# A change to a kernel

A Trainium2 kernel in raw Bass. Each change is traced through the code before it is run; then its result is given, and at the end why.

## The inputs

From the reference program:

~~~python
D_MODEL = 1024
BATCH = 1
SEQ = 512
DEPTH = 2
MLA_HEADS = 8
MLA_Q_LORA = 256
MLA_KV_LORA = 128
MLA_NOPE = 64
MLA_ROPE = 32
MLA_V = 64
MLA_WIDTH = MLA_HEADS * MLA_V
DIFF_HEADS = 4
DIFF_HEAD_DIM = 64
DIFF_WIDTH = DIFF_HEADS * 2 * DIFF_HEAD_DIM
DIFF_ROT = DIFF_HEAD_DIM // 4
ROPE_THETA = 500000.0
Q_BLOCK = 128
DEEPNORM_ALPHA = (2 * DEPTH) ** 0.25
DEEPNORM_BETA = (8 * DEPTH) ** -0.25
LN_EPS = 1e-5
RMS_EPS = 1e-6
IN_SPLITS = (MLA_Q_LORA, MLA_KV_LORA, MLA_ROPE, MLA_WIDTH,
             DIFF_WIDTH, DIFF_WIDTH, DIFF_WIDTH, DIFF_WIDTH, 2 * D_MODEL)
IN_COLS = sum(IN_SPLITS)
SSM_WIDTH = 512
SSM_GROUP = 16
SSM_GROUPS = SSM_WIDTH // SSM_GROUP
SSM_STATE = 64
LOG_DT_MIN = math.log(1e-3)
LOG_DT_MAX = math.log(1e-1)
ATTN_HEADS = 8
HEAD_DIM = 64
ATTN_WIDTH = ATTN_HEADS * HEAD_DIM
D_FF = 2816
FFN_RES = 0.5
N_SUB = 3
IN_WIDTH = SSM_WIDTH + 3 * ATTN_WIDTH + ATTN_HEADS + 2 * D_MODEL
_drawn_inputs = setup_inputs
def setup_inputs(seed=0):
    out = dict(first_inputs(seed))
    for name, value in second_inputs(seed + 1).items():
        if name != "x":
            out[name + "_2"] = value
    return out
def setup_inputs(seed=0):
    import zlib
    import numpy as np
    out = dict(_drawn_inputs(seed))
    spreads = {}
    factors = {'g_q': 8.0,
     'w_q_up': 3.417,
     'g_kv': 8.0,
     'w_kv_up': 3.075,
     'diff_lambda': 2.829,
     'g_diff': 8.0,
     'w_branch_a': 3.06,
     'b_merge': 8.0,
     'mod_b_2': 2.9,
     'norm_pre_2': 4.306,
     'norm_post_2': 5.621,
     'ssm_a_re_2': 200.0,
     'ssm_a_im_2': 65.64,
     'ssm_log_dt_2': 80.832,
     'ssm_b_re_2': 118.52,
     'ssm_b_im_2': 114.736,
     'ssm_c_re_2': 126.632,
     'ssm_c_im_2': 125.856}
    for name, (base, spread) in spreads.items():
        noise = np.random.default_rng([zlib.crc32(name.encode()), seed]).standard_normal(out[name].shape)
        drawn = base * np.exp(spread * noise) if base else spread * noise
        out[name] = __import__('jax').numpy.asarray(drawn.astype(out[name].dtype))
    for name, factor in factors.items():
        out[name] = (out[name] * factor).astype(out[name].dtype)
    return out
~~~

## The kernel

This version passes the check below. Parts that the changes do not touch are left out, as marked.

~~~python
import math
import numpy as np
import concourse.bass as bass
from concourse import mybir
from contextlib import ExitStack
F32 = mybir.dt.float32
F32R = mybir.dt.float32r
ALU = mybir.AluOpType
ACT = mybir.ActivationFunctionType
AX = mybir.AxisListType
P = 128
D = 1024
T = 512
DEPTH = 2
KT = D // P
TT = T // P
# ... lines 17 to 35 left out
SW, SG, SN, SP_ = 512, 16, 16, 64
NG = SW // SG
# ... lines 38 to 45 left out
CH = 8
NC = T // CH
# ... lines 48 to 85 left out
        own.hi_done, own.lo_done, own.used = sem("w_hi_done"), sem("w_lo_done"), sem("w_used")
# ... lines 87 to 90 left out
        self.ring = ring.signals(self.sem)
# ... lines 92 to 114 left out
    nc.tensor.matmul(out, wl, xh, start=start, stop=False)
    nc.tensor.matmul(out, wh, xl, start=False, stop=False)
    return nc.tensor.matmul(out, wh, xh, start=False, stop=stop)
# ... lines 118 to 120 left out
def values(nc, pe, ring, b0, xh, xl, out, after=None):
# ... lines 122 to 142 left out
        last = nc.tensor.matmul(out[r, 0:P], weight, x[:, g * P:(g + 1) * P], start=start, stop=stop)
# ... lines 144 to 147 left out
        last = nc.tensor.matmul(out[:, g * P:(g + 1) * P], one_row, r, start=True, stop=True)
# ... lines 149 to 151 left out
        last = nc.tensor.matmul(out[:, t * P:(t + 1) * P], r[:, t:t + 1].broadcast_to([P, P]), ident, start=True, stop=True)
    return last
def first_block(nc, block, mem, consts, own, prev, after, bank, xT, xh, xl, l, w_in, g_q, w_q_up, g_kv, w_kv_up,
# ... lines 155 to 157 left out
    ring, evac, s_x, sem = own.ring, own.evac, own.x_ready, own.sem
# ... lines 159 to 179 left out
    SG = mem("SG", [P, 2 * TT, T], F32)
# ... lines 181 to 232 left out
    B_QD, B_KD, B_UP, B_VD, B_GA, B_GB, B_F = 4, 8, 12, 16, 20, 24, 28
    B_T = B_F + 3 * NG1
    B_BB = B_T + 3
    B_OUT = B_BB + NG1 + 1 + 4 * (KT - NG1 - 1)
# ... lines 237 to 269 left out
    before = [max((d for d in range(i) if slot_of[d] is not None and slot_of[d] == slot_of[i]), default=-1) for i in range(NCH)]
    load_at, at = [], 0
    for i in range(NCH):
# ... lines 273 to 276 left out
        at = max(at, first if before[i] < 0 else chunk_at[before[i]] + 9)
# ... lines 278 to 286 left out
    used, turn = [0] * 8, {}
# ... lines 288 to 361 left out
    own.used, own.end, own.spreads, own.s_spread = used, B_END, 2 + HD, s_spread
# ... lines 363 to 365 left out
    def free(pe, label):
        b, k = turn[label]
        if k:
            pe.wait_ge(evac[b], k)
        elif prev is not None:
            pe.wait_ge(prev.evac[b], prev.used[b])
        return bank[b]
    def held(label):
        return bank[turn[label][0]]
    def read(ins, label):
        return ins.then_inc(evac[turn[label][0]], 1)
    def wait_read(eng, label):
        b, k = turn[label]
        eng.wait_ge(evac[b], k + 1)
# ... lines 380 to 388 left out
    def _(sp):
# ... lines 390 to 428 left out
        if prev is None:
            sp.dma_start(tables[:, :], big[:, :]).then_inc(s_tab, 16)
            for i in range(4):
                part = slice(i * 256, i * 256 + 256)
# ... lines 433 to 472 left out
    def _(pe):
        def weights(n, s):
            pe.wait_ge(ring.lo_done, n + 1)
            return ring.hi[s], ring.lo[s]
        def product(out, n, s, kt, x, x_lo, wait=None, m=P):
            wh, wl = weights(n, s)
            for k in range(kt):
                if wait is not None:
                    pe.wait_ge(wait, k + 1)
                c = slice(k * P, k * P + m)
                last = mm3(nc, out, wh[:, c], wl[:, c], x[:, k, :], x_lo[:, k, :], k == 0, k == kt - 1)
# ... lines 484 to 494 left out
        for k in range(KT):
            pe.wait_ge(s_x, k + 1)
            for s in range(3):
                wh, wl = weights(s, s)
                c = slice(k * P, (k + 1) * P)
                last = mm3(nc, banks[s], wh[:, c], wl[:, c], xh[:, k, :], xl[:, k, :], k == 0, k == KT - 1)
                if k == KT - 1:
                    last.then_inc(ring.used, 1)
        product(free(pe, ("lat", 3)), 3, 3, KT, xh, xl).then_inc(ring.used, 1)
# ... lines 504 to 516 left out
        def swap(i, src, rot, rows=slice(0, P)):
            out = free(pe, ("r", i))
            nc.tensor.matmul(out[rows, :], rot[rows, rows], src, start=True, stop=True).then_inc(s_rotated, 1)
        for s in range(4):
            n = B_QD + s
            product(free(pe, ("qd", s)), n, s, KT, xh, xl).then_inc(ring.used, 1)
# ... lines 523 to 534 left out
        for s in range(4):
            n = B_KD + s
            product(free(pe, ("kd", s)), n, s, KT, xh, xl).then_inc(ring.used, 1)
            wait_read(pe, ("qd", s))
            swap(s, QD[:, s, :], rot_d)
        for b in range(2):
            wh, wl = weights(B_UP + b, b)
            pe.wait_ge(s_cn, 2)
            for h in range(4 * b, 4 * b + 4):
                out = free(pe, ("qh", h))
                for k in range(2):
                    c = slice(k * 384 + (h % 4) * QK, k * 384 + (h % 4) * QK + QK)
                    last = mm3(nc, out[0:QK, :], wh[:, c], wl[:, c], cnh[:, k, :], cnl[:, k, :], k == 0, k == 1)
            last.then_inc(ring.used, 1)
            for s in range(4):
# ... lines 550 to 552 left out
                else:
                    wait_read(pe, ("qh", s))
                    swap(8 + s, QT[NOPE:QK, s, :], rot_a, slice(NOPE, QK))
        wh, wl = weights(B_UP + 2, 2)
        pe.wait_ge(s_cn, 3)
        for h in range(HA):
            if h >= 4:
                wait_read(pe, ("qh", h))
                swap(8 + h, QT[NOPE:QK, h, :], rot_a, slice(NOPE, QK))
            c = slice(h * NOPE, (h + 1) * NOPE)
            last = mm3(nc, free(pe, ("kh", h))[0:NOPE, :], wh[:, c], wl[:, c], cnh[:, 2, :], cnl[:, 2, :], True, True)
            last.then_inc(s_up if h < HA - 1 else ring.used, 1)
        wh, wl = weights(B_UP + 3, 3)
        for t in range(TT):
            c = slice(t * P, (t + 1) * P)
            out = free(pe, ("va", t))
            nc.tensor.matmul(out[:, :], cnh[:, 2, c], wl[:, 0:AW], start=True, stop=False)
            nc.tensor.matmul(out[:, :], cnl[:, 2, c], wh[:, 0:AW], start=False, stop=False)
            last = nc.tensor.matmul(out[:, :], cnh[:, 2, c], wh[:, 0:AW], start=False, stop=True)
# ... lines 572 to 575 left out
        values(nc, pe, ring, B_VD, xh, xl, lambda t: free(pe, ("vd", t)), lambda b: mod_turns(B_VD + b))
        def fill(n):
            kind, m = filler(n)
            x, x_lo, kt = {"ba": (YAh, YAl, 4), "bb": (YBh, YBl, 4)}.get(kind, (xh, xl, KT))
# ... lines 580 to 601 left out
        def attend_a(i, keys):
# ... lines 603 to 608 left out
            c = slice(q * P, (q + 1) * P)
            for k in keys:
                for side in range(2):
                    h, r = 2 * p + side, slice(side * VH, side * VH + VH)
# ... lines 613 to 627 left out
        def scores_d(j):
# ... lines 629 to 631 left out
            for m in range(2):
                r = slice(m * DH, (m + 1) * DH)
# ... lines 634 to 683 left out
        for k, s in [(k, s) for k in range(KT - 2) for s in range(4)] + [(k, s) for s in range(4) for k in (KT - 2, KT - 1)]:
            if s == 0:
                pe.wait_ge(s_m, k + 1)
            for s in (s,):
                wh, wl = weights(B_OUT + s, (B_OUT + s) % 4) if k == 0 else (ring.hi[(B_OUT + s) % 4], ring.lo[(B_OUT + s) % 4])
                cc = slice(k * P, (k + 1) * P)
                last = mm3(nc, banks[s], wh[:, cc], wl[:, cc], MH[k][:, :], ML[k][:, :], k == 0, k == KT - 1)
# ... lines 691 to 710 left out
        for m in range(4, KT):
            n = B_OUT + m
            wh, wl = weights(n, n % 4)
            out = free(pe, ("out", m))
            for k in range(KT):
                if m == 4 and k == 2:
                    nc.tensor.matmul(free(pe, "near"), ones[:, 1, :], xT[:, 0, :], start=True, stop=True).then_inc(s_stat, 1)
                cc = slice(k * P, (k + 1) * P)
                last = mm3(nc, out, wh[:, cc], wl[:, cc], MH[k][:, :], ML[k][:, :], k == 0, k == KT - 1)
# ... lines 720 to 728 left out
    def _(act):
# ... lines 730 to 734 left out
        if prev is None:
            for i in range(KT):
                act.wait_ge(s_xturn, i + 1)
                nc.scalar.activation(xh[:, i, :], held(("in", i)), ACT.Copy).then_inc(s_xhi, 1)
# ... lines 739 to 781 left out
        for s in range(4):
            act.wait_ge(ring.used, B_GA + s + 1)
            nc.scalar.activation(SG[:, s, :], held(("ga", s))[:, :], ACT.Tanh, scale=0.5).then_inc(s_th, 1)
# ... lines 785 to 817 left out
        def gate(n):
            kind, m = filler(n)
            act.wait_ge(ring.used, n + 1)
            if kind == "gb":
                nc.scalar.activation(SG[:, 4 + m, :], held((kind, m))[:, :], ACT.Tanh, scale=0.5).then_inc(s_th, 1)
# ... lines 823 to 868 left out
        for m in range(KT):
            act.wait_ge(s_norm, m + 1)
            nc.scalar.activation(xT[:, m, :], xT[:, m, :], ACT.Identity, bias=vcol[:, V_LB + m:V_LB + m + 1]).then_inc(s_final, 1)
            if after is not None:
                act.wait_ge(s_final, m + 1)
                nc.scalar.activation(xh[:, m, :], xT[:, m, :], ACT.Copy).then_inc(s_high, 1)
# ... lines 875 to 877 left out
    def _(dve):
        step = Count(s_dve)
        V = nc.vector
        if prev is None:
            for i in range(KT):
                dve.wait_ge(s_xhi, i + 1)
                V.tensor_tensor(xl[:, i, :], held(("in", i)), xh[:, i, :].bitcast(F32), ALU.subtract).then_inc(s_x, 1)
# ... lines 885 to 919 left out
        rope, every = slice(NOPE, QK), slice(0, P)
# ... lines 921 to 945 left out
        def chunk(i):
# ... lines 947 to 949 left out
            for k in range(2):
                w = mraw[slot][:, k * 512:(k + 1) * 512]
                cc = cs[:, 2 * (i % 4) + k:2 * (i % 4) + k + 1]
                if i % 4 == k == 0:
                    ins = V.tensor_scalar(macc[:, :], w, cc, None, ALU.mult)
                else:
                    ins = V.scalar_tensor_tensor(macc[:, :], w, cc, macc[:, :], ALU.mult, ALU.add)
# ... lines 957 to 968 left out
        def half_chunk(h):
            i, k = FIRST_CH + h // 2, h % 2
            w, cc = mhalf[h % 3][:, :], cs[:, 2 * (i % 4) + k:2 * (i % 4) + k + 1]
            dve.wait_ge(s_hload[h % 3], 16 * (h // 3) + 16)
            if i % 4 == k == 0:
                if i > FIRST_CH:
                    dve.wait_ge(s_mturn, i // 4)
                ins = V.tensor_scalar(macc_c[:, :], w, cc, None, ALU.mult)
            else:
                dve.wait_ge(s_hused, h)
                ins = V.scalar_tensor_tensor(macc_c[:, :], w, cc, macc_c[:, :], ALU.mult, ALU.add)
            ins.then_inc(s_hused, 1)
        def gated(i):
            label = ("ga", i) if i < 4 else ("gb", i - 4)
            dve.wait_ge(s_th, i + 1)
            read(V.scalar_tensor_tensor(SG[:, i, :], SG[:, i, :], 1.0, held(label)[:, :], ALU.add, ALU.mult), label)
        for n in range(B_VD, B_GB):
            chunks(n)
            if n >= B_GA:
                gated(n - B_GA)
# ... lines 989 to 991 left out
        def gate_pair(p):
            dve.wait_ge(s_att, 2 * p + 2)
            read(V.scalar_tensor_tensor(SG[:, p, :], held(("o", p))[:, :], 0.5, SG[:, p, :],
# ... lines 995 to 1024 left out
        def finish_head(h):
# ... lines 1026 to 1030 left out
            step.done(dve, V.tensor_tensor(OD[:, h, :], OD[:, h, :], SG[:, 4 + h, :], ALU.mult))
            split_dve(nc, dve, step, YBh[:, h, :], YBl[:, h, :], OD[:, h, :]).then_inc(s_yb, 1)
        def taken(n):
            kind, m = filler(n)
            if kind == "gb":
                gated(4 + m)
# ... lines 1037 to 1057 left out
        for t in range(4):
            wait_read(dve, ("o", t))
            split_dve(nc, dve, step, YAh[:, t, :], YAl[:, t, :], SG[:, t, :]).then_inc(s_ya, 1)
# ... lines 1061 to 1155 left out
        def low_next(m):
            if after is not None:
                dve.wait_ge(s_high, m + 1)
                V.tensor_tensor(xl[:, m, :], xT[:, m, :], xh[:, m, :].bitcast(F32), ALU.subtract).then_inc(after.x_ready, 1)
# ... lines 1160 to 1176 left out
def second_block(nc, mem, consts, ring, bank, xT, xh, xl, l, mod_b, norm_pre,
                 norm_post, ffn_w_in, ffn_w_out, mix_w_in, forget_b, a_re, a_im, log_dt, b_re, b_im,
                 c_re, c_im, ssm_d, glu_w, attn_w_out, mix_w_out, mod_cols):
    ident, mask, ones, eps, u_dram, y_dram, g_dram = consts
# ... lines 1181 to 1185 left out
    GP = NG // 2
# ... lines 1187 to 1195 left out
    pcol = mem("pcol", [P, 3, GP], F32)
    ldt = mem("ldt", [P, 2], F32)
    Br, Bi = mem("Br", [P, GP, SG], F32), mem("Bi", [P, GP, SG], F32)
# ... lines 1199 to 1207 left out
    dmat = mem("dmat", [P, CH, SG], F32, over="ones")
    Bbr, Bbi = mem("Bbr", [P, GP + 1, SG], F32), mem("Bbi", [P, GP + 1, SG], F32)
    ident_r, mask_r = mem("ident_r", [P, P], F32R, over="vrow2"), mem("mask_r", [P, P], F32R, over="prow")
    pick = mem("pick", [P, HF], F32R)
    big = mem.at
    HH = mem("HH", [P, FT, T], F32R)
    HL = mem("HL", [P, FT, T], F32R)
    y = mem("y", [P, KT, T], F32, over="xh")
    ysq = [mem(f"ysq{i}", [P, T], F32, over="xl", skip=4 * T * i) for i in range(2)]
    ycr = [mem(f"ycr{i}", [P, T], F32, over="xl", skip=4 * T * (2 + i)) for i in range(2)]
    tot = {x: mem(f"tot_{x}", [P, T], F32, over="xl", skip=4 * T * (4 + i)) for i, x in enumerate(("sq", "ysq", "ycr"))}
    mem.at = big
# ... lines 1220 to 1222 left out
    Cr, Ci = mem("Cr", [P, GP, 9, SG], F32), mem("Ci", [P, GP, 9, SG], F32)
    Kn = mem("Kn", [P, CH, P], F32)
    Btr, Bti = mem("Btr", [P, GP, P], F32), mem("Bti", [P, GP, P], F32)
    Mt = mem("Mt", [P, NG, P], F32)
    us = mem("us", [P, 4, CH, NC], F32)
    PWr, PWi = mem("PWr", [P, CH, GP], F32), mem("PWi", [P, CH, GP], F32)
# ... lines 1229 to 1233 left out
    small = {x: mem(x, [P, GP], mybir.dt.int32 if x == "ki" else F32, **home(x)) for x in places}
    small.update((x, mem(x, [P, GP], F32)) for x in ("rho", "u_r", "u_i", "v_r", "v_i"))
    ki = small["ki"]
    PW0r, PW0i = (mem(x, [P, CH, GP], F32, over="rstd", skip=1024 + 512 * i) for i, x in enumerate(("PW0r", "PW0i")))
    b1, b2 = (mem(x, [P, GP, SG], F32, over="acc2", skip=1024 * i) for i, x in enumerate(("b1", "b2")))
    mem.at = big
    fwide = mem("fwide", [P, KT, P], F32, over="VT")
    fwh, fwl = mem("fwh", [P, KT, P], F32R, over="Kn"), mem("fwl", [P, KT, P], F32R, over="VT", skip=4 * KT * P)
    half = 4 * GP * NC
    T1r, T1i = mem("T1r", [P, GP, P], F32, over="Mt"), mem("T1i", [P, GP, P], F32, over="Mt", skip=4 * GP * P)
    ct = [mem(f"ct{i}", [P, GP, CH, SG], F32, over=x) for i, x in enumerate(("Btr", "Bti"))]
    ccol = mem("ccol", [P, 2, GP, SG], F32, over="Mt")
    crow = mem("crow", [P, 2, 4, 2, SP_], F32, over="Mt", skip=4096)
    z1, z2 = (mem(x, [P, GP, NC // 2], F32, over="Mt", skip=8192 + i * half // 2) for i, x in enumerate(("z1", "z2")))
    tt_ = [mem(f"tt{i}", [P, GP, P], F32, over="Btr", skip=i * 4 * GP * P) for i in range(2)]
    U = mem("U", [P, NG, NC], F32, over="us")
    Er, Ei = (mem(x, [P, GP, NC], F32, over="th0", skip=i * half) for i, x in enumerate(("Er", "Ei")))
    sa, sb = (mem(x, [P, GP // 2, NC], F32, over="Btr", skip=half + i * half // 2) for i, x in enumerate(("sa", "sb")))
    Zr, Zi, Xr = (mem(x, [P, GP, NC], F32, over="Btr", skip=i * half) for i, x in ((0, "Zr"), (2, "Zi"), (3, "Xr")))
    Yc = mem("Yc", [P, NG, NC], F32, over="Kn")
    gt = mem("gt", [P, 4, T], F32, over="Kn")
    ych = mem("ych", [P, 4, CH, NC], F32, over="Bti")
    zh, zl = mem("zh", [P, 4, T], F32R, over="Bti"), mem("zl", [P, 4, T], F32R, over="Kn")
    gtv = gt[:, :, :].rearrange("p t (c s) -> p t s c", s=CH)
# ... lines 1258 to 1265 left out
    nmax, rsum, rinv = (mem(x, [P, 32], F32, over="PWr", skip=128 * i) for i, x in enumerate(("nm2", "rs2", "ri2")))
    ring = ring.signals(sem)
    evac = [sem(f"evacuated{b}") for b in range(8)]
    names = ("vectors_in", "vectors_turned", "vectors_ready", "c_ready", "modulation", "h_split",
             "square", "square_taken", "y_scaled", "y_square", "y_cross", "sums_taken", "mean_ready", "root_ready", "root_spread",
             "tanh", "hidden", "params_in", "dt_spread",
             "tanh_r", "tanh_x", "sines", "r_ready", "x_ready", "angle_ready", "c_rows", "c_turned", "c_cols",
             "b_powers", "b_turned", "c_powers", "k_taps", "m_cleared", "m_in", "u_out", "u_in", "injected",
             "states", "chunk_out", "gate_out0", "gate_out1", "gate_in0", "gate_in1", "y_out", "y_in", "y_sum", "gelu_square", "gelu_arg", "gelu_tanh",
             "skip_added", "z_split", "f_split", "f_logits", "f_biased", "f_exp", "f_log", "cum_ready", "scores", "maxima",
             "probs", "turned", "attended", "o_high", "merged", "dve_step", "tables", "pre_std", "post_ready",
             "scaled", "new_mean", "h_high", "y_added")
    s = {x: sem(x) for x in names}
    used, turn = [0] * 8, {}
    def hold(label, b):
        turn[label] = (b, used[b])
        used[b] += 1
# ... lines 1283 to 1302 left out
    NF = 2 * KT
    NFA = 10
    parts = [(f, range(a, b)) for i in range(0, NF - NFA, 3) for f, cuts in
# ... lines 1306 to 1310 left out
    for i in range(8):
        hold(("bt", i), 4 + i % 4)
    for i in range(2):
        hold(("xr", i), 4 + i)
        hold(("xi", i), 6 + i)
    for f in range(2, NFA):
# ... lines 1317 to 1332 stand in the diff
    for m in range(KT):
        for i, x in enumerate(("zv", "zg", "ab")):
            hold((x, m), 3 * (m % 2) + i)
    for m in range(KT):
        hold(("mo", m), m % 4)
    for label, b in (("sq1", 7), ("ysq1", 6), ("ycr1", 5), ("post1", 4), ("pre2", 7)):
# ... lines 1339 to 1351 left out
    def free(pe, label):
        b, k = turn[label]
        if k:
            pe.wait_ge(evac[b], k)
        return bank[b]
    def held(label):
        return bank[turn[label][0]]
    def read(ins, label):
        return ins.then_inc(evac[turn[label][0]], 1)
    def wait_read(eng, label):
        b, k = turn[label]
        eng.wait_ge(evac[b], k + 1)
# ... lines 1364 to 1370 left out
    B_U = B_OF[0] + 32
    B_K, B_Q, B_V, B_G = B_U + 4, B_U + 8, B_U + 12, B_U + 16
    B_MG = B_G + NF
# ... lines 1374 to 1389 left out
    def _(sp):
        def parameters():
            sp.dma_start(prow[0:GP, :], a_re[bass.ds(l, 1)].rearrange("a (g h) p -> (a g) (h p)", h=2)).then_inc(s["params_in"], 16)
            sp.dma_start(prow[GP:2 * GP, :], a_im[bass.ds(l, 1)].rearrange("a (g h) p -> (a g) (h p)", h=2)).then_inc(s["params_in"], 16)
            sp.dma_start(ldt[2 * GP:3 * GP, :], log_dt[bass.ds(l, 1)].rearrange("a (g h) -> (a g) h", h=2)).then_inc(s["params_in"], 16)
# ... lines 1395 to 1398 left out
            for a in range(4):
                own = ssm_d[bass.ds(l, 1)].rearrange("a (q j h m) -> a q j h m", q=2, j=CH, h=2)[:, a % 2, :, a // 2, :]
                sp.dma_start(dmat[32 * a:32 * a + SG, :, :], own.broadcast_to([SG, CH, SG])).then_inc(s["params_in"], 16)
        def ffn(sub):
            def hidden(i):
                for b in range(4):
                    col = i * (2 * P) + (b // 2 * P + b % 2 * FF)
                    cols = bass.ds(col, P) if not isinstance(i, int) else slice(col, col + P)
# ... lines 1407 to 1418 left out
        def gate(f):
            column(B_G + f, (M_GA, M_GB)[f % 2], KT - 1 - f // 2)
# ... lines 1421 to 1428 left out
        def merge_block(i):
            if i % 2 == 0:
                glu_block(i // 2)
            else:
                fetch(sp, ring, B_MG + i, (B_MG + i) % 4, awo[:, :, i // 2 * P:(i // 2 + 1) * P])
# ... lines 1434 to 1449 left out
        uv = u_dram.rearrange("(g n) (s c) -> n s g c", n=SG, s=CH)
        for t in range(CH):
            sp.dma_start(U[t * SG:(t + 1) * SG, :, :], uv[:, t, :, :]).then_inc(s["u_in"], 16)
        def taps(*steps):
            for t in steps:
                for a in range(4):
                    to = Mt[t * SG:(t + 1) * SG, :, 0:(CH - t) * SG].rearrange("p (q j h) c -> p q j h c", q=2, h=2)[:, a % 2, :, a // 2, :]
                    sp.dma_start(to, Kn[32 * a:32 * a + SG, :, t * SG:P]).then_inc(s["m_in"], 16)
        for f in range(10):
            gate(f)
        sp.wait_ge(s["m_cleared"], 1)
        sp.wait_ge(s["skip_added"], 4)
        for i in range(4):
            taps(2 * i, 2 * i + 1)
# ... lines 1464 to 1478 stand in the diff
        for m in range(2, KT):
            if m > 2:
                for i in range(2 * m + 4, 2 * m + 6):
                    if i < 2 * KT:
                        merge_block(i)
                    else:
# ... lines 1485 to 1494 left out
    def _(pool):
# ... lines 1496 to 1501 left out
        quads(4, B_G + 4)
        for b in range(2):
            split_lo(nc, pool, ring, B_G + 4 + b, b, BLK)
        pool.wait_ge(s["b_turned"], 8)
        nc.gpsimd.memset(Mt[:, :, :].rearrange("p g c -> p (g c)"), 0.0).then_inc(s["m_cleared"], 1)
        for b in range(2, 4):
            split_lo(nc, pool, ring, B_G + 4 + b, b, BLK)
        quads(B_G + 8, B_END)
    @block.tensor
    def _(pe):
        def weights(n, b):
            pe.wait_ge(ring.lo_done, n + 1)
            return ring.hi[b], ring.lo[b]
        def product(out, n, b, kt, x, x_lo, wait=None, off=0, k0=0, total=None, at=0):
            wh, wl = weights(n, b)
            total = total or kt
            for k in range(kt):
                if wait is not None:
                    pe.wait_ge(wait, at + k0 + k + 1)
                cc = slice(off + k * P, off + k * P + P)
                last = mm3(nc, out, wh[:, cc], wl[:, cc], x[:, k0 + k, :], x_lo[:, k0 + k, :],
                           k0 + k == 0, k0 + k == total - 1)
            return last
        def products(labels, n0, x, x_lo, at, banks=None):
            banks = banks or [free(pe, label) for label in labels]
            order = [(k, b) for k in range(KT - 2) for b in range(4)] + [(k, b) for b in range(4) for k in (KT - 2, KT - 1)]
            for k, b in order:
                if b == 0:
                    pe.wait_ge(s["h_split"], at + k + 1)
                wh, wl = weights(n0 + b, b) if k == 0 else (ring.hi[b], ring.lo[b])
                cc = slice(k * P, k * P + P)
                last = mm3(nc, banks[b], wh[:, cc], wl[:, cc], x[:, k, :], x_lo[:, k, :], k == 0, k == KT - 1)
                if k == KT - 1:
                    last.then_inc(ring.used, 1)
        def sums(out, x, start, stop):
            for g in range(TT):
                r = slice(32 * g, 32 * g + 32)
# ... lines 1539 to 1583 left out
        def ffn(sub):
            if sub == 0:
                entry_norm()
            def hidden(i):
                for b in range(4):
                    pe.wait_ge(evac[b], i + turn[f"in{sub}"][b])
                    n = i * 4 + (B_IN[sub] + b)
                    product(bank[b], n, b, KT, xh, xl).then_inc(ring.used, 1)
# ... lines 1592 to 1594 left out
            products(None, B_IN[sub], xh, xl, 16 * sub, bank[0:4])
            with nc.tensor.Fori(1, FT // 2) as i:
                hidden(i)
            for m in range(KT):
                pe.wait_ge(evac[m % 2], m // 2 + turn[f"out{sub}"][m % 2])
                for b in range(4):
                    n = 4 * m + (B_OF[sub] + b)
                    if sub == m == 0 and b == 2:
                        pe.wait_ge(s["dt_spread"], 1)
                        out = free(pe, "prow")
                        nc.tensor.transpose(out[:, 0:3 * GP], prow[0:3 * GP, :], ident[0:3 * GP, 0:3 * GP]).then_inc(s["vectors_turned"], 1)
# ... lines 1606 to 1610 left out
        products([("u", t) for t in range(4)], B_U, xh, xl, 8)
# ... lines 1612 to 1617 left out
        for q, b0 in (("k", B_K), ("q", B_Q)):
            for t in range(4):
                product(free(pe, (q, t)), b0 + t, t, KT, xh, xl).then_inc(ring.used, 1)
        pe.wait_ge(s["f_split"], 1)
        out = free(pe, "f")
        for k in range(KT):
            last = mm3(nc, out, fwh[:, k, :], fwl[:, k, :], xh[:, k, :], xl[:, k, :], k == 0, k == KT - 1)
        last.then_inc(s["f_logits"], 1)
        values(nc, pe, ring, B_V, xh, xl, lambda t: free(pe, ("v", t)))
        def gate(f, ks=range(KT)):
            out = free(pe, ("g", f)) if 0 in ks else held(("g", f))
            wh, wl = weights(B_G + f, f % 4)
            for k in ks:
                cc = slice(k * P, k * P + P)
                last = mm3(nc, out, wh[:, cc], wl[:, cc], xh[:, k, :], xl[:, k, :], k == 0, k == KT - 1)
            if KT - 1 in ks:
                last.then_inc(ring.used, 1)
        def gate_parts(g):
            f, ks = parts[g]
            gate(f, ks)
# ... lines 1638 to 1640 left out
        for i in range(2):
            out = free(pe, ("kt", i))
            for j in range(4 * i, 4 * i + 4):
                o = out[:, j % 4 * P:(j % 4 + 1) * P]
                for a in (0, 2, 1, 3):
                    gp, h = a % 2 * 8 + j, a // 2
                    r, to = slice(h * SP_, h * SP_ + SP_), slice(32 * a, 32 * a + 32)
# ... lines 1648 to 1664 left out
        for part, label in ((Btr, "xr"), (Bti, "xi")):
            for i in range(2):
                out = free(pe, (label, i))
                for g8 in range(8):
                    gp = 8 * i + g8
                    for h in range(2):
                        r = slice(h * SP_, (h + 1) * SP_)
                        last = nc.tensor.matmul(out[r, g8 * NC:(g8 + 1) * NC], part[:, gp, r], U[:, 2 * gp + h, :], start=True, stop=True)
# ... lines 1673 to 1680 left out
        def scores(g):
            p, q = divmod(g, TT)
            n = (q + 1) * P
            out = [free(pe, ("s", 2 * g + side))[:, 0:n] for side in range(2)]
            for side in range(2):
                r = slice(side * 64, side * 64 + 64)
                nc.tensor.matmul(out[side], QT[r, p, q * P:n], KTr[r, p, 0:n], start=True, stop=False)
            for side in range(2):
                h, r = 2 * p + side, slice(side * 64, side * 64 + H2)
# ... lines 1690 to 1708 stand in the diff
            out = free(pe, ("t", j))
            for k in range(q + 1):
                last = nc.tensor.transpose(out[:, k * P:(k + 1) * P], PX[j % 4][:, k * P:(k + 1) * P], ident[:, :])
            last.then_inc(s["turned"], 1)
        def attend(g):
            p, q = divmod(g, TT)
            out = free(pe, ("o", p)) if q == 0 else held(("o", p))
            c = slice(q * P, (q + 1) * P)
            for side in range(2):
                wait_read(pe, ("t", 2 * g + side))
            for k in range(q + 1):
                for side in range(2):
                    h, r = 2 * p + side, slice(side * 64, side * 64 + 64)
                    ins = nc.tensor.matmul(out[r, c], VT[:, k, h * 64:(h + 1) * 64], PTr[side][:, k, :],
                                           start=k == 0, stop=k == q)
                    if k == q == TT - 1:
                        ins.then_inc(s["attended"], 1)
        scores(0)
        scores(1)
# ... lines 1728 to 1741 stand in the diff
            if m == 0:
                pe.wait_ge(s["z_split"], 4)
            product(free(pe, ("zg", m)), n, n % 4, 4, zh, zl, off=512)
            product(free(pe, ("zv", m)), n, n % 4, 4, zh, zl).then_inc(ring.used, 1)
            if m == 0:
                wait_read(pe, ("o", HF // 2 - 1))
# ... lines 1748 to 1755 left out
    def _(act):
# ... lines 1757 to 1787 left out
        def shift(i, k):
# ... lines 1789 to 1792 left out
            nc.scalar.activation(xh[:, k, :], th[k % 2][:, :], ACT.Identity, bias=modc[:, i, 0, k:k + 1]).then_inc(s["h_high"], 1)
# ... lines 1794 to 1848 left out
        for t in range(4):
            act.wait_ge(ring.used, B_U + t + 1)
            read(nc.scalar.activation(us[:, t, :, :], held(("u", t)).rearrange("p (c s) -> p s c", s=CH), ACT.Copy), ("u", t))
# ... lines 1852 to 1865 left out
        for t in range(3):
            hi(B_G + t)
        for t in range(4):
            act.wait_ge(ring.used, B_V + 4)
            read(nc.scalar.activation(VT[:, t, :], held(("v", t)), ACT.Copy), ("v", t))
            if t == 0:
                hi(B_G + 3)
        def gate(f):
            act.wait_ge(ring.used, B_G + f + 1)
# ... lines 1875 to 1881 left out
            hi(B_G + 4 + f)
# ... lines 1883 to 1894 left out
            read(nc.scalar.activation(dst[:, i % 4 * 4:i % 4 * 4 + 4, :].rearrange("p g c -> p (g c)"), held(("bt", i)), ACT.Copy), ("bt", i))
        for f in range(2, NFA - 1):
            gate(f)
        def take_chunk(i):
            act.wait_ge(s["chunk_out"], i + 1)
            read(nc.scalar.activation(Yc[:, 16 * (i // 2):16 * (i // 2) + 16, :].rearrange("p (g h) c -> p h g c", h=2)[:, i % 2], held(("y", i)).rearrange("p (g c) -> p g c", g=8), ACT.Copy), ("y", i))
# ... lines 1901 to 1907 stand in the diff
                nc.scalar.activation(gt[:, t - 1, :], gt[:, t - 1, :], ACT.Tanh, scale=math.sqrt(2 / math.pi)).then_inc(s["gelu_tanh"], 1)
        def exps(j):
            n = (place(j)[1] + 1) * P
            if j >= 4:
                act.wait_ge(s["turned"], j - 3)
            act.wait_ge(s["maxima"], j + 1)
# ... lines 1914 to 1918 left out
        act.wait_ge(s["states"], 4)
# ... lines 1920 to 1922 left out
        for j in range(NI):
            p, q, side, h = place(j)
            if side == q == 0 and p:
                keep_pair(p - 1)
            act.wait_ge(s["turned"], j + 1)
            read(nc.scalar.activation(PTr[side][:, 0:q + 1, :],
                                      held(("t", j))[:, 0:(q + 1) * P].rearrange("p (k t) -> p k t", t=P), ACT.Copy), ("t", j))
            if side:
                g = j // 2
# ... lines 1932 to 1939 stand in the diff
            gelu(j)
        keep_pair(HF // 2 - 1)
        for m in range(KT):
            n = B_MG + 2 * m
            act.wait_ge(ring.used, n + 1)
            if m >= 2:
# ... lines 1946 to 1961 left out
    def _(dve):
        step = Count(s["dve_step"])
        V, S = nc.vector, small
# ... lines 1965 to 2006 left out
        def entry_norm():
# ... lines 2008 to 2011 left out
            at = {}
# ... lines 2013 to 2023 left out
        def low(i, k):
            dve.wait_ge(s["h_high"], 8 * i + k + 1)
            V.scalar_tensor_tensor(xl[:, k, :], th[k % 2][:, :], modc[:, i, 0, k:k + 1], xh[:, k, :].bitcast(F32), ADD, SUB).then_inc(s["h_split"], 1)
        def exit_norm(i):
# ... lines 2028 to 2043 left out
            at = {}
            def part(k):
# ... lines 2046 to 2048 left out
                else:
                    step.mark(ins)
                    at[k] = step.n
            def added(k):
                if k == KT - 1:
                    wait_read(dve, label)
                else:
                    dve.wait_ge(step.sem, at[k])
                V.tensor_tensor(xT[:, k, :], xT[:, k, :], y[:, k, :], ADD).then_inc(s["y_sum"], 1)
            def scaled(k):
                dve.wait_ge(s["y_sum"], 8 * i + k + 1)
# ... lines 2060 to 2064 left out
            if i == 2:
# ... lines 2066 to 2069 left out
                dve.wait_ge(s["y_sum"], 8 * i + KT)
# ... lines 2071 to 2087 left out
        def prepare(m):
            if m == 0:
                dve.wait_ge(s["vectors_turned"], 2)
                read(V.tensor_copy(pcol[:, :, :].rearrange("p i g -> p (i g)"), held("prow")[:, 0:3 * GP]), "prow")
# ... lines 2092 to 2142 left out
            if m == 4:
                step.done(dve, V.memset(Bbr[:, GP, :], 0.0))
                step.done(dve, V.memset(Bbi[:, GP, :], 0.0))
                t1, t2 = b1[:, :, :], b2[:, :, :]
                fr, fi = (f[x][:, :, None].broadcast_to([P, GP, SG]) for x in ("fr", "fi"))
                cmul(Bbr[:, 0:GP, :], Bbi[:, 0:GP, :], fr, fi, Br[:, :, :], Bi[:, :, :], t1, t2)
# ... lines 2149 to 2153 left out
        def ffn(sub):
# ... lines 2155 to 2175 left out
            if sub == 0:
                dve.wait_ge(s["params_in"], 16 * 10)
                V.tensor_copy(prow[2 * GP:3 * GP, :].rearrange("g (h p) -> g h p", h=2),
                              ldt[2 * GP:3 * GP, :, None].broadcast_to([GP, 2, SP_])).then_inc(s["dt_spread"], 1)
                for a in range(4):
                    q = slice(32 * a, 32 * a + SG)
                    step.mark(V.tensor_tensor(dmat[q, :, :], dmat[q, :, :], ident[q, None, q].broadcast_to([SG, CH, SG]), MUL))
# ... lines 2183 to 2209 left out
        while k < NC:
            br, bi = (f[x][:, :, None].broadcast_to([P, GP, k]) for x in (a, b))
            cmul(Er[:, :, k:2 * k], Ei[:, :, k:2 * k], Er[:, :, 0:k], Ei[:, :, 0:k], br, bi, z1[:, :, 0:k], z2[:, :, 0:k])
            k *= 2
            if k < NC:
                cmul(f[c2], f[d2], f[a], f[b], f[a], f[b], f["w1"], f["w2"])
                a, b, c2, d2 = c2, d2, a, b
        for i, label in enumerate(("crow_r", "crow_i")):
            dve.wait_ge(s["c_turned"], i + 1)
            for h in range(2):
                r = slice(h * SP_, (h + 1) * SP_)
                src = held(label)[r, :].rearrange("p (q h m) -> p q h m", h=2, m=SG)[:, :, h, :]
# ... lines 2222 to 2227 left out
        full = [P, GP, CH, SG]
# ... lines 2229 to 2231 left out
        step.done(dve, V.tensor_copy(Cr[:, :, CH, :], ccol[:, 0, :, :]))
        ts(Ci[:, :, CH, :], ccol[:, 1, :, :], -1.0, MUL)
        tt(ta, pr, cr, MUL)
        tt(tb, pi, ci, MUL)
        V.tensor_tensor(Cr[:, :, 0:CH, :], ta, tb, SUB).then_inc(s["c_powers"], 1)
# ... lines 2237 to 2239 left out
        flat = [x.rearrange("p g j m -> p g (j m)") for x in (Ci[:, :, 0:CH, :], ta, tb)]
        V.scalar_tensor_tensor(flat[0], flat[1], -1.0, flat[2], MUL, SUB).then_inc(s["c_powers"], 1)
        dve.wait_ge(s["c_powers"], 2)
        full = [P, GP, CH - 1, SG]
        pr, pi = (w.rearrange("p j g -> p g j")[:, :, :, None].broadcast_to(full) for w in (PWr[:, 1:CH, :], PWi[:, 1:CH, :]))
        br, bi = (w[:, 0:GP, None, :].broadcast_to(full) for w in (Bbr, Bbi))
        ta, tb, outr, outi = (x.rearrange("p g (s n) -> p g s n", s=CH)[:, :, 0:CH - 1, :] for x in (tt_[0][:, :, :], tt_[1][:, :, :], T1r[:, :, :], T1i[:, :, :]))
        step.done(dve, V.tensor_copy(T1r[:, :, P - SG:P], Bbr[:, 0:GP, :]))
        step.done(dve, V.tensor_copy(T1i[:, :, P - SG:P], Bbi[:, 0:GP, :]))
# ... lines 2249 to 2262 left out
        for r in (slice(32, H2), slice(96, 64 + H2)):
# ... lines 2264 to 2267 left out
        for a in range(4):
            own = Kn[32 * a:32 * a + SG, :, P - SG:P]
            V.tensor_tensor(own, own, dmat[32 * a:32 * a + SG, :, :], ADD).then_inc(s["skip_added"], 1)
        dve.wait_ge(s["injected"], 4)
        step.done(dve, V.tensor_copy(Xr[:, :, :], f["rho"][:, :, None].broadcast_to([P, GP, NC])))
# ... lines 2273 to 2275 left out
        for i in range(2):
            g = slice(8 * i, 8 * i + 8)
            xr, xi = (held((x, i)).rearrange("p (g c) -> p g c", g=8)[:, :, 0:NC - 1] for x in ("xr", "xi"))
            er, ei = Er[:, g, 1:NC], Ei[:, g, 1:NC]
            a, b = sa[:, :, 1:NC], sb[:, :, 1:NC]
            tt(a, xr, er, MUL)
            tt(b, xi, ei, MUL)
            tt(Zr[:, g, 1:NC], a, b, ADD)
# ... lines 2284 to 2287 left out
            tt(Zi[:, g, 1:NC], a, b, SUB)
# ... lines 2289 to 2291 left out
        for i in range(2):
            g = slice(8 * i, 8 * i + 8)
# ... lines 2294 to 2297 left out
            V.tensor_tensor(Xr[:, g, :], t1, t2, SUB).then_inc(s["states"], 1)
            dve.wait_ge(s["states"], 2 * i + 1)
            tt(t1, zr, ei, MUL)
            tt(t2, zi, er, MUL)
            V.tensor_tensor(zi, t1, t2, ADD).then_inc(s["states"], 1)
            dve.wait_ge(s["states"], 2 * i + 2)
        def gelu(j):
            t, what = divmod(j - 21, 2)
            if what == 0 and 0 <= t < 4:
                dve.wait_ge(s["gelu_square"], t + 1)
                ts(gt[:, t, :], gt[:, t, :], 0.044715, MUL, 1.0, ADD)
                V.tensor_tensor(gtv[:, t, :, :], gtv[:, t, :, :], ych[:, t, :, :], MUL).then_inc(s["gelu_arg"], 1)
            t -= 1
            if what == 0 and 0 <= t < 4:
                dve.wait_ge(s["gelu_tanh"], t + 1)
                stt(gtv[:, t, :, :], gtv[:, t, :, :], 1.0, ych[:, t, :, :], ADD, MUL)
# ... lines 2314 to 2330 left out
        for g in range(NS):
# ... lines 2332 to 2365 left out
    first, last = min(x.num for x in sems), max(x.num for x in sems)
# ... lines 2367 to 2370 left out
class Memory:
    def __init__(self, nc, base, end):
        self.nc, self.at, self.end, self.place, self.tag = nc, base, end, {}, ""
    def __call__(self, name, shape, dtype, over=None, skip=0):
# ... lines 2375 to 2378 left out
        if over is None:
            at = self.at
            self.at += size
            assert self.at <= self.end, (name, self.at - self.end)
        else:
            at = self.place[over] + skip
        self.place[name] = at
        return self.nc.alloc_sbuf_tensor_at(name + self.tag, shape, dtype, offset=at)
def program(nc, out, arg):
# ... lines 2388 to 2392 left out
    with ctx:
# ... lines 2394 to 2402 left out
        ring = Ring(*([mem(f"w_{kind}{s}", [P, BLK], dtype) for s in range(RING)]
                      for kind, dtype in (("raw", F32), ("hi", F32R), ("lo", F32R))))
        mod_cols = mem("mod_cols", [P, DEPTH, MODC // P], F32)
        xT = mem("xT", [P, KT, T], F32)
        xh = mem("xh", [P, KT, T], F32R)
        xl = mem("xl", [P, KT, T], F32R)
        u_dram, y_dram = (nc.dram_tensor(x, (SW, T), F32, kind="Internal").ap() for x in ("u_scratch", "y_scratch"))
        g_dram = nc.dram_tensor("g_scratch", (12, P, T), F32, kind="Internal").ap()
        start = mem.at
        def turn_out():
            rows = mem("rows_out", [P, TT, D], F32)
            mem.at = start
# ... lines 2415 to 2438 left out
        for l in range(DEPTH):
            mem.at, mem.tag = start, f"_l{l}"
            first_block(nc, block, mem, (ident, rot_a, rot_d, rope_dram, ones, eps), own[l], own[l - 1] if l else None,
                        own[l + 1] if l + 1 < DEPTH else None, bank, xT, xh, xl, l, *(arg[x] for x in FIRST), lam_dram,
# ... lines 2443 to 2450 left out
        mem.at = start
        if SECOND:
            with nc.Fori(0, DEPTH) as l:
                second_block(nc, mem, (ident, mask, ones, eps, u_dram, y_dram, g_dram), ring, bank, xT, xh, xl, l,
                             *(arg[x] for x in SECOND), mod_cols)
            mem.at = start
# ... lines 2457 to 2477 left out
~~~

## The check

Each version is built for the chip and then run in the instruction-level simulator with its race detector on. The run must end, and the outputs must be finite and agree with the reference within bounds. A version can fail by a data race, a semaphore race, a deadlock, NaN or inf, wrong values, a read of memory that it has not written, or a refusal by the build. The simulator fills memory that was never written with NaN and refuses most reads of bytes that still belong to an earlier tile.

## Change 1, to the kernel above

~~~diff
--- before.py
+++ after.py
@@ -1317,16 +1317,16 @@
         hold(("g", f), f % 4 if f < NFA - 2 else f - NFA + 8)
     NI = HF * TT
     NS = NI // 2
-    YS = 2
+    YN = 8
     for f in range(NFA, NF):
         hold(("g", f), 7)
-    for j in range(2 * YS + 8):
+    for j in range(2 * YN):
         hold(("t", j), 4)
     for i in range(4):
         hold(("y", i), 5)
     for j in range(NI):
         hold(("s", j), j % 4)
-        if j >= 2 * YS + 8:
+        if j >= 2 * YN:
             hold(("t", j), 4 + j % 2)
     for p in range(HF // 2):
         hold(("o", p), 6)
@@ -1464,15 +1464,21 @@
             gate(10 + i)
         for f in (14, 15):
             gate(f)
+        yv = y_dram.rearrange("(g m) (t c) -> m t g c", m=SG, t=CH)
+        def y_half(i):
+            wait_read(sp, ("y", 2 * i + 1))
+            g = slice(i * GP, (i + 1) * GP)
+            for t in range(CH):
+                sp.dma_start(yv[:, CH - 1 - t, g, :], Yc[t * SG:(t + 1) * SG, g, :]).then_inc(s["y_out"], 16)
+            sp.wait_ge(s["y_out"], 16 * 8 * (i + 1))
+            sp.dma_start(ych[:, 2 * i:2 * i + 2, :, :].rearrange("p t s c -> p t (s c)"),
+                         y_dram.rearrange("(t p) c -> p t c", p=P)[:, 2 * i:2 * i + 2, :]).then_inc(s["y_in"], 16)
         for i in range(3):
             merge_block(i)
-        wait_read(sp, ("y", 3))
-        yv = y_dram.rearrange("(g m) (t c) -> m t g c", m=SG, t=CH)
-        for t in range(CH):
-            sp.dma_start(yv[:, CH - 1 - t, :, :], Yc[t * SG:(t + 1) * SG, :, :]).then_inc(s["y_out"], 16)
-        sp.wait_ge(s["y_out"], 16 * 8)
-        sp.dma_start(ych[:, :, :, :].rearrange("p t s c -> p t (s c)"), y_dram.rearrange("(t p) c -> p t c", p=P)).then_inc(s["y_in"], 16)
-        for i in range(3, 10):
+        y_half(0)
+        merge_block(3)
+        y_half(1)
+        for i in range(4, 10):
             merge_block(i)
         for f in (10, 11):
             sp.wait_ge(*kept(f))
@@ -1690,19 +1696,35 @@
                 nc.tensor.matmul(out[side], pick[r, h:h + 1].broadcast_to([H2, P]), cum_hl[r, 0:n], start=False, stop=False)
             for side in range(2):
                 nc.tensor.matmul(out[side][:, q * P:n], ident_r[:, :], mask_r[:, :], start=False, stop=True).then_inc(s["scores"], 1)
-        def y_product(i):
-            if i == 0:
+        def y_and_gate(step):
+            f, ks = parts[step]
+            i, at = step // 2, step % 2 * 4
+            if step == 0:
                 pe.wait_ge(s["m_in"], 16 * 32)
                 pe.wait_ge(s["states"], 4)
-            out = free(pe, ("y", i))
-            for g8 in range(8):
-                g = 16 * (i // 2) + 2 * g8 + i % 2
+            out = free(pe, ("y", i)) if at == 0 else held(("y", i))
+            gated = free(pe, ("g", f)) if 0 in ks else held(("g", f))
+            wh, wl = weights(B_G + f, f % 4)
+            for n in range(4):
+                g = 16 * (i // 2) + 2 * (at + n) + i % 2
                 r = slice(g % 2 * SP_, g % 2 * SP_ + SP_)
-                o = out[:, g8 * NC:(g8 + 1) * NC]
+                o = out[:, (at + n) * NC:(at + n + 1) * NC]
+                dense = n < len(ks)
+                if dense:
+                    k = ks[n]
+                    cc = slice(k * P, k * P + P)
+                    nc.tensor.matmul(gated, wl[:, cc], xh[:, k, :], start=k == 0, stop=False)
                 nc.tensor.matmul(o, Mt[:, g, :], U[:, g, :], start=True, stop=False)
+                if dense:
+                    nc.tensor.matmul(gated, wh[:, cc], xl[:, k, :], start=False, stop=False)
                 nc.tensor.matmul(o, Cr[r, g // 2, 0:8, :].rearrange("p j m -> p (j m)"), Xr[r, g // 2, :], start=False, stop=False)
+                if dense:
+                    last = nc.tensor.matmul(gated, wh[:, cc], xh[:, k, :], start=False, stop=k == KT - 1)
+                    if k == KT - 1:
+                        last.then_inc(ring.used, 1)
                 last = nc.tensor.matmul(o, Ci[r, g // 2, 0:8, :].rearrange("p j m -> p (j m)"), Zi[r, g // 2, :], start=False, stop=True)
-            last.then_inc(s["chunk_out"], 1)
+            if at:
+                last.then_inc(s["chunk_out"], 1)
         def turn_probs(j):
             q = place(j)[1]
             pe.wait_ge(s["probs"], j + 1)
@@ -1728,14 +1750,15 @@
         gate(NFA - 1)
         for g in range(NS):
             turn_probs(2 * g)
-            if g < YS + 4:
+            if g < YN:
                 scores(g + 2)
             turn_probs(2 * g + 1)
-            if YS + 4 <= g < NS - 2:
+            if YN <= g < NS - 2:
                 scores(g + 2)
-            if YS <= g < YS + 4:
-                y_product(g - YS)
-            gate_parts(g)
+            if g < YN:
+                y_and_gate(g)
+            else:
+                gate_parts(g)
             attend(g)
         for m in range(KT):
             n = B_MG + 2 * m
@@ -1901,7 +1924,7 @@
         def gelu(j):
             t, what = divmod(j - 20, 2)
             if what == 0 and 0 <= t < 4:
-                act.wait_ge(s["y_in"], 16)
+                act.wait_ge(s["y_in"], 16 * (t // 2 + 1))
                 nc.scalar.activation(gtv[:, t, :, :], ych[:, t, :, :], ACT.Square).then_inc(s["gelu_square"], 1)
             if what == 0 and 0 <= t - 1 < 4:
                 act.wait_ge(s["gelu_arg"], t)
@@ -1932,8 +1955,8 @@
                 for i in (2 * g + 4, 2 * g + 5):
                     if i < NI:
                         exps(i)
-                if YS <= g < YS + 4:
-                    take_chunk(g - YS)
+                if g < YN and g % 2:
+                    take_chunk(g // 2)
                 f, ks = parts[g]
                 if KT - 1 in ks:
                     gate(f)
~~~

### Trace

1. The diff in order.
 - Constants: `YS` becomes `YN = 8`. The `t` labels 0..15 sit in bank 4, and `y` keeps bank 5 ahead of the later `t`.
 - SP: `y_half(i)` splits the Yc → y_dram → ych trip in two, through `y_out` and `y_in`, with `merge_block(3)` between the halves.
 - PE: `y_product` becomes `y_and_gate`, which interleaves the `y` matmuls (bank 5) with gate matmuls (bank 7) and increments `ring.used` and `chunk_out`.
 - PE loop: `scores` and `y_and_gate` run for g < 8.
 - ACT `gelu`: the wait on `y_in` becomes 16 * (t // 2 + 1).
 - ACT: `take_chunk(g // 2)` runs at odd g < 8.

2. Bank holds. HF = 8 and TT = 4 give NI = 32 and NS = 16. Labels ("t", 0..15) take bank 4 and ("y", 0..3) take bank 5; t16 returns to bank 4, and t17 is the first `t` in bank 5. PE writes t17 at g = 8, after y3 at g = 7. `free` makes t17 wait for the evacuation of y3, which `take_chunk(3)` gives on ACT at g = 7. The hold order matches the use order.

3. Do the interleaved groups spoil each other's accumulation? The Trainium skill's PSUM page says a starting matmul clears the written bits of its whole bank on the quadrants it writes. `gated` is a label with f ≥ 10, held by `hold(("g", f), 7)`, and `out` is bank 5. The banks differ, so a `start=True` on `Mt` cannot clear the gate's bits. Inside bank 5, each `o` finishes its three matmuls before the next n starts, so no open group is cleared. This closes.

4. Does the dense part cover all of `ks`? The loop makes four trips, and `dense = n < len(ks)` drops any k beyond four. The cuts of `parts` are left out. Six gates of eight k make 48 k over 16 parts, three on average, so lengths up to four are plausible. The unseen line decides, and nothing printed contradicts it.

5. Do the PE and ACT waits form a cycle?
 - g = 0: PE runs y_and_gate(0), with i = 0 and at = 0, so there is no `chunk_out`.
 - g = 1: at = 4, the columns of y0 are finished and `chunk_out` = 1. ACT at j = 3 reads t3, runs exps(6) and exps(7), then `take_chunk(0)`.
 - g = 2: `free(("y", 1))` needs that read. ACT reaches it without needing anything from PE at g = 2, because scores(3) was issued at g = 1.
 - g = 7: `chunk_out` = 4 and `take_chunk(3)` runs.
 
 At g = 6 and 7, `scores(g + 2)` now stands before turn_probs(2g + 1). Its banks held scores 2g and 2g + 1, whose exps ACT issues in group g - 2. No cycle appears.

6. Does `y_half(0)` read a finished Yc? It waits for ("y", 1). `take_chunk(0)` and `take_chunk(1)` write `Yc[:, 16 * (i // 2):...]`, groups 0..15, and g = slice(0, 16) is the part sent. Rows 0..255 of y_dram then come back into `ych[:, 0:2]`, and the wait for 16 * 8 on `y_out` stands between. The second half covers groups 16..31 after y3 and waits for 256. The source side is ordered.

7. Which bytes does the new early write to `ych` land on? `ych = mem("ych", [P, 4, CH, NC], F32, over="Bti")`. CH = 8 and NC = 512 // 8 = 64, so one t is 8 * 64 * 4 = 2048 bytes and the whole is 8192. `Btr, Bti` are allocated one after the other at 16 * 128 * 4 = 8192 bytes each (GP = NG // 2 = 16), so Bti begins at Btr + 8192.
 
 `half = 4 * GP * NC` = 4096. The line `Zr, Zi, Xr = (mem(x, [P, GP, NC], F32, over="Btr", skip=i * half) for i, x in ((0, "Zr"), (2, "Zi"), (3, "Xr")))` puts Zi at Btr + 8192 and Xr at Btr + 12288. Zi is therefore bytes 0..4095 of Bti and Xr is bytes 4096..8191. `ych[:, 0:2]` is exactly Zi, and `ych[:, 2:4]` is exactly Xr.

8. Who still reads Zi when `y_half(0)` writes? The products of `y_and_gate` end each n with `nc.tensor.matmul(o, Ci[...], Zi[r, g // 2, :], ...)`.
 - Step 4: i = 2, at = 0, n = 0 gives g = 16 and reads Zi[0:64, 8, :], bytes 2048..2303 of Zi.
 - Step 7: i = 3, at = 4, n = 3 gives g = 16 + 14 + 1 = 31 and reads Zi[64:128, 15, :], the last 256 bytes.
 
 All of steps 4..7 read the upper half of Zi, and the first `ych` DMA overwrites all 4096 bytes on all 128 partitions.

9. Does anything order those reads before the DMA? Its conditions are `wait_read(sp, ("y", 1))`, met by ACT in group 3, and `y_out` ≥ 128, raised by SP's own DMAs. Before `y_half(0)` stand merge_blocks 0..2, whose fetch waits are left out. Those are loads for ring numbers B_MG..B_MG + 2, and their raw slots last held B_G + 12..B_G + 14. The printed `hi(B_G + 4 + f)` stands in ACT's `gate(f)`, so numbers up to B_G + 14 follow gates no later than 10. With three gates over the first eight parts, gate 10 ends early in that run, near g = 2, not after g = 7. In the other direction, PE at step 4 waits for evac[5] and the weights, neither of which waits for `y_in`. The DMA and the reads at g = 4..7 are unordered, so the race detector has a write and a read of the same SBUF bytes. If the DMA lands first, y2 and y3 come out wrong.
 
 Before the change, `wait_read(sp, ("y", 3))` stood ahead of the only `ych` write and covered every read of Zi and Xr. `y_half(1)` still has that cover for Xr.

10. A second place: ACT waits for `y_in` ≥ 16 at j = 20, and both `ych` DMAs add to `y_in`. SP issues the second after y3 and `y_out` ≥ 256, with no wait on `y_in`. The DMA page of the Trainium skill says two DMAs in flight on one semaphore can fill each other's count and that one queue does not order their completion. The wait for 16 could be met partly by the second transfer only if both were in flight together. This would be a semaphore race, met later than step 9's conflict.

11. The remaining `gelu` waits are consistent: t = 0, 1 wait for 16 and t = 2, 3 wait for 32. The gate operands `wl`, `wh`, `xh` and `xl` are those of `gate`.

12. Weighing. The overlay of `ych[:, 0:2]` on Zi follows from printed sizes and is unordered against PE steps 4..7; it comes first in time. The `y_in` count is a second doubt, reached at j = 20. Wrong values would be a consequence of the first. The forecast is a data race on the bytes of Zi.

Verdict before the run: it fails with a data race (chance of passing: 4 in 100).

### Result

The version failed with a data race.

~~~text
RaceCondition: Single-core race (core 0)
WRITE(ych_10842) without proper synchronization with prior op READ(Zi_10838) which is PE instruction #6761, but this WRITE is only synchronized with PE instructions through #6739. The current op is SDMA packets on HWDGE queue of SP (qSPDynamicHW) engines 0,1,2,3,4,5,6,7,8,9,10,11,12,13,14,15 (#497 on engine 0).
Prior Instruction I-13717 :  PE Matmult out=[dt.float32@bank5_set:[[512, 128], [1, 64]]] in=[dt.float32@Zi_10838_set+512:[[1024, 64], [1, 64]], dt.float32@Ci_10778_set+1152:[[2304, 64], [1, 128]]] start_tensor_calc=False stop_tensor_calc=True tile_size=(64, 128) tile_position=(0, 0) 
Current Instruction I-11303 :  SP DMACopy wait:S[y_out]>=128 out=[dt.float32@ych_10842_set:[[2048, 128], [512, 2], [1, 512]]] in=[dt.float32@y_scratch_set:[[512, 128], [65536, 2], [1, 512]]] queue=qSPDynamicHW mode=Copy oob_is_err=True cce_op=AluOpType.bypass single_packet=False ant_dge_precooked=True  update:S[y_in]+=16
~~~

## Trying a fix

Steps 7 to 9 found it: the message's write is `y_half(0)` into `ych[:, 0:2]`, its read step 4's first `Zi` matmul, g = 16, offset 512 elements. Step 10's shared `y_in` gets a wait too. Both loads must follow `("y", 3)`; moving `ych` onto `Btr` would hit the upper half of `Yc`.

~~~diff
--- before.py
+++ after.py
@@ -1472,4 +1472,7 @@
                 sp.dma_start(yv[:, CH - 1 - t, g, :], Yc[t * SG:(t + 1) * SG, g, :]).then_inc(s["y_out"], 16)
             sp.wait_ge(s["y_out"], 16 * 8 * (i + 1))
+        def y_load(i):
+            if i:
+                sp.wait_ge(s["y_in"], 16 * i)
             sp.dma_start(ych[:, 2 * i:2 * i + 2, :, :].rearrange("p t s c -> p t (s c)"),
                          y_dram.rearrange("(t p) c -> p t c", p=P)[:, 2 * i:2 * i + 2, :]).then_inc(s["y_in"], 16)
@@ -1479,4 +1482,6 @@
         merge_block(3)
         y_half(1)
+        y_load(0)
+        y_load(1)
         for i in range(4, 10):
             merge_block(i)
~~~

Both loads now follow ACT's read of `("y", 3)`, which follows PE's last reads of `Zi` and `Xr`. The second load starts only after `y_in` reaches 16, so it cannot fill the first count. The early store of half of `Yc` and the interleaved products stay. No new wait depends on PE beyond g = 7, so a cycle is unlikely. The cuts of `parts` and the left-out fetch waits remain the risk. Chance of passing: 84 in 100.

The patched version passed the check.

The run confirms that with both loads after the read of `("y", 3)` the race is gone; the patched version was not run on a chip. The patch cures the fault. It gives up the early load of `ych[:, 0:2]`, and `y_load(1)` also waits for `y_load(0)` to land, so the two loads cannot overlap. The split stores and the interleaved products stay. No run tested the `y_in` wait alone.

## Why change 1 failed

The message and step 7's overlay decide it: a write must be ordered after every earlier read of the same bytes. Before the change, the single wait for `("y", 3)` ahead of the only `ych` write protected both `Zi` and `Xr`. On a chip the result could be wrong: nothing orders the DMA after TensorE's reads of `Zi` for y2 and y3, and an early landing would corrupt y2 and y3 (not run).

The trace in hindsight. The forecast was right. Steps 7 to 9 decided it and hold: the overlay arithmetic, the first exposed read and the missing wait, all of which the message matches.

Step 4 left the cuts of `parts` open; the patched version runs the same loop and passed, which speaks against a part longer than four. Step 9 leaned on left-out fetch waits and guessed where gate 10 ends; the message settles that doubt for the reported read, since the ordering reaches only #6739.

Step 10's second doubt, the two loads on one `y_in`, was not reported. The DMA page of the Trainium skill says that one transfer's increments can fill the other's count when both are in flight; here `y_half(1)`'s eight stores and the wait for `y_out` ≥ 256 stand between the two loads. The patched version keeps one `y_in` and waits for the first load's 16 before it issues the second, so the later increments are ordered after those that ACT's first wait counts.

To carry over. When one transfer is split so that its first half starts earlier, check what else occupies the destination's bytes, overlays included, and whether the earlier wait still covers every remaining reader of them. Check too that a wait for the first half's count cannot be met by the second half.
